# A change to a kernel

A Trainium2 kernel in raw Bass. Each change is traced through the code before it is run; then its result is given, and at the end why.

## The inputs

From the reference program:

~~~python
D_MODEL = 1024
BATCH = 1
SEQ = 512
DEPTH = 1
D_CONV = D_MODEL
CONV_A_WIDTH = 3
EXPAND = 2
D_INNER = EXPAND * D_MODEL
HEAD_DIM = 64
N_HEADS = D_INNER // HEAD_DIM
N_GROUPS = 4
D_STATE = 128
SSD_CONV_WIDTH = 4
CHUNK = 128
D_XBC = D_INNER + 2 * N_GROUPS * D_STATE
D_FF = 2816
FFN_CONV_WIDTH = 3
N_IN = 2 * D_MODEL + 3 * D_CONV + D_INNER + D_XBC + N_HEADS
EPS = 1e-5
DT_MIN = 1e-3
DT_MAX = 1e-1
HGRN_KDIM = 128
HGRN_VDIM = 128
HGRN_HEADS = D_MODEL // HGRN_KDIM
HGRN_WIDTH = HGRN_HEADS * HGRN_KDIM
GLA_CHUNK = 64
SG_CHUNK = 128
SG_GROUP_CH = 128
SG_GROUPS = D_MODEL // SG_GROUP_CH
SG_WIDTH = SG_GROUPS * SG_GROUP_CH
IN_SPLITS = (HGRN_WIDTH, HGRN_WIDTH, HGRN_WIDTH, HGRN_WIDTH, HGRN_WIDTH,
             SG_WIDTH, SG_WIDTH, SG_WIDTH, D_MODEL, D_MODEL)
IN_WIDTH = 5 * HGRN_WIDTH + 3 * SG_WIDTH + 2 * D_MODEL
RMS_EPS = 1e-6
LN_EPS = 1e-5
LB_FLOOR = 1e-20
_drawn_inputs = setup_inputs
def setup_inputs(seed=0):
    out = dict(first_inputs(seed))
    for name, value in second_inputs(seed + 1).items():
        if name != "x":
            out[name + "_2"] = value
    return out
def setup_inputs(seed=0):
    import zlib
    import numpy as np
    out = dict(_drawn_inputs(seed))
    spreads = {}
    factors = {'ssd_conv_b': 3.712,
     'd_skip': 7.921,
     'ssd_norm_w': 5.303,
     'norm_ffn_w': 3.828,
     'ffn_conv_b': 5.904,
     'gnorm_w_2': 4.373,
     'ln_w_2': 6.084,
     'ln_b_2': 30.778,
     'b_s_2': 2.825}
    for name, (base, spread) in spreads.items():
        noise = np.random.default_rng([zlib.crc32(name.encode()), seed]).standard_normal(out[name].shape)
        drawn = base * np.exp(spread * noise) if base else spread * noise
        out[name] = __import__('jax').numpy.asarray(drawn.astype(out[name].dtype))
    for name, factor in factors.items():
        out[name] = (out[name] * factor).astype(out[name].dtype)
    return out
~~~

## The kernel

This version passes the check below. Parts that the changes do not touch are left out, as marked.

~~~python
from contextlib import ExitStack
import numpy as np
import concourse.bass as bass
from concourse import mybir
P = 128
T = 512
D = 1024
KT = D // P
D_INNER = 2 * D
HEADS = 32
HEAD_DIM = 64
GROUPS = 4
# ... lines 13 to 15 left out
FT = D_FF // P
NCH = T // P
# ... lines 18 to 32 left out
Q2, FF2, FB2, I2, GA2, U2, V2, GB2, MA2, MB2 = (D * k for k in range(10))
# ... lines 34 to 41 left out
NPAR = sum(c for _, c in PARAMS)
PHASES = [
    ("conv_a", 2, 12, 12, 0), ("dt", 1, 1, 1, 0), ("gate_a", 2, 4, 4, 0), ("w_a_out", 2, 4, 0, 4),
# ... lines 45 to 52 stand in the diff
        self.name, self.iters, self.blocks, self.atiles, self.dtiles = phase
def spans():
    out, n, a, d = {}, 0, 0, 0
# ... lines 56 to 61 stand in the diff
def build(nc, x_in, wall, par_in, consts_in, masks_in, ws_in, bs_in, out):
    ctx = ExitStack()
    with ctx:
        base = [-(-nc.sbuf_base // 64) * 64]
        def place(name, shape, dtype, at):
            return nc.alloc_sbuf_tensor_at(name, shape, dtype, offset=at)
        def fixed(name, shape, dtype):
            size = int(np.prod(shape[1:])) * (1 if dtype == U8 else 4)
            at = base[0]
            base[0] += -(-size // 64) * 64
            return place(name, shape, dtype, at)
# ... lines 73 to 95 left out
        F = base[0]
        free = nc.sbuf_usable_end - F
        K = 1024
# ... lines 99 to 149 left out
        SA = place("SA", [P, KT, T], F32, F + 16 * K)
        R = place("R", [P, 5, T], F32, F + 32 * K)
        Kd = place("Kd", [P, 2, T], F32, F + 42 * K)
        G = place("G", [P, 2, T], F32, F + 46 * K)
        v_tok = place("v_tok", [P, NCH, P], F32, F + 50 * K)
        att = place("att", [P, 2, T], F32, F + 52 * K)
        XL = place("XL", [P, 4, T], F32, F + 56 * K)
        Sd = place("Sd", [P, 2, NCH - 1, P], F32, F + 80 * K)
        k_tok = place("k_tok", [P, NCH - 1, P], F32, F + 83 * K)
        tot = place("tot", [P, 2, NCH], F32, F + 84 * K + 512)
        dtot = place("dtot", [P, 2, NCH], F32, F + 84 * K + 544)
        rsum = place("rsum", [P, T // BOTTOM], F32, F + 84 * K + 1024)
        resets = place("resets", [P, T], F32, F + 86 * K)
# ... lines 163 to 169 left out
        ps = [ctx.enter_context(nc.psum_tensor(f"bank{k}", [P, T], F32)) for k in range(8)]
        accA, accD, side = ps[0:2], ps[2:4], ps[4:8]
        landed = [sem(f"landed{s}") for s in range(RING)]
        hi_done, lo_done, block_done = sem("hi_done"), sem("lo_done"), sem("block_done")
        evacA, evacD = sem("evacA"), sem("evacD")
# ... lines 175 to 181 left out
        c_ready, c_used, c_silu = sem("conv_ready"), sem("conv_used"), sem("conv_silu")
# ... lines 183 to 193 left out
        r_used, l_ln, l_k, l_floor, v_turned, v_taken = (
            sem(f"hg_{k}") for k in "used ln k floor vturned vtaken".split())
        x_diff, x_exp, x_pair, x_mm, x_put = (sem(f"hg_{k}") for k in "diff exp pair mm put".split())
        e_diff, e_exp, e_mul, k_turned, k_taken, st_mm, st_done = (
            sem(f"hg_{k}") for k in "ediff eexp emul kturned ktaken stmm stdone".split())
        o_mm, o_sq, o_stat, o_rstd, ya_split, n_split = (
            sem(k) for k in "o_mm o_sq o_stat o_rstd ya_split n_split".split())
        block = ctx.enter_context(nc.Block())
        class Chain:
            def __init__(self, eng, s):
                self.eng, self.s, self.base, self.per, self.i, self.k = eng, s, 0, 0, 0, 0
            def __call__(self, ins):
                self.k += 1
                ins.then_inc(self.s, 1)
                self.eng.wait_ge(self.s, self.i * self.per + (self.base + self.k))
        def loop(eng, span, body, chain=None, per=0):
            rolled = span.name in ROLLED
# ... lines 211 to 220 stand in the diff
            else:
                for i in range(span.iters):
                    body(i)
            if chain:
                chain.per = chain.i = 0
        def blk(span, i, c):
            return i * span.blocks + (span.n0 + c)
        def tile_at(t, k, n=1):
            return t[:, bass.ds(k, n)] if not isinstance(k, int) else t[:, k:k + n]
        def one(t, k):
            if isinstance(k, int):
                return t[:, k]
            return t[:, bass.ds(k, 1)].rearrange("p o t -> p (o t)")
        def col(name, k):
            if isinstance(k, int):
# ... lines 236 to 255 left out
        def _(pe):
            pe.sem_inc(block_done, RING)
            pe.sem_inc(s_y, 2)
            def wblock(span, i, c, moving, acc, kts=range(KT), at=0, start=True, stop=True):
                xh, xl = moving
                slot = (span.n0 + c) % RING
                pe.wait_ge(lo_done, blk(span, i, c) + 1)
                kts = list(kts)
                for k in kts:
                    for j, (w, x) in enumerate(((w_high, xh), (w_high, xl), (w_low, xh))):
                        ins = pe.matmul(acc[:], w[:, slot, k], x[:, at + k],
                                        start=start and k == kts[0] and j == 0,
                                        stop=stop and k == kts[-1] and j == 2)
                ins.then_inc(block_done, 1)
            def freeA(span, i, t):
                pe.wait_ge(evacA, i * span.atiles + (span.a0 + t + 1))
# ... lines 272 to 276 left out
            def plainA(name, moving):
                span = SPANS[name]
                def body(i):
                    for c in range(span.blocks):
                        freeA(span, i, c)
                        wblock(span, i, c, moving, accA[(span.a0 + c) % 2])
                loop(pe, span, body)
            def plainD(name, moving):
                span = SPANS[name]
                def body(i):
                    for c in range(span.blocks):
                        freeD(span, i, c)
                        wblock(span, i, c, moving, accD[(span.d0 + c) % 2])
                loop(pe, span, body)
            U = (u_high, u_low)
# ... lines 292 to 368 left out
            def body(i):
                for gg in range(2):
                    ssd_group(i, gg)
# ... lines 372 to 380 left out
            def body(i):
                for t in range(2):
                    freeD(span, i, t)
                    for half in range(2):
                        pe.wait_ge(y_split, (half + 1) * KT)
                        wblock(span, i, 2 * t + half, (y_high, y_low), accD[(span.d0 + t) % 2],
                               at=half * KT, start=half == 0, stop=half == 1)
# ... lines 388 to 395 left out
            def body(i):
                for t in range(4):
                    freeD(span, i, t)
                    for part in range(3):
                        wblock(span, i, 3 * t + part, (f_high, f_low), accD[(span.d0 + t) % 2],
                               kts=range(KT) if part < 2 else range(3 * KT - FT, KT),
                               at=part * KT if part < 2 else FT - KT, start=part == 0, stop=part == 2)
# ... lines 403 to 415 left out
            def body(i):
# ... lines 417 to 427 left out
                for c in range(span.blocks):
                    freeA(span, i, c)
                    wblock(span, i, c, U, accA[(span.a0 + c) % 2])
# ... lines 431 to 436 left out
                        ins = pe.transpose(side[1][:, n * P:(n + 1) * P], vn[:, c % 2, n * P:(n + 1) * P], ident)
                    ins.then_inc(vn_turned, 1)
                mix(3)
# ... lines 440 to 457 stand in the diff
                        d, lev = n // 6, n % 6
                        x = XL[:, n % 3]
                        for c in range(NCH):
# ... lines 461 to 464 left out
                                o = side[n % 2][:, c * P // 2:(c + 1) * P // 2].rearrange("p (b t) -> p b t", t=h)
                                ins = pe.matmul(o, x[:, cs], q, start=True, stop=True)
                            else:
# ... lines 468 to 473 stand in the diff
                        if d == 0:
                            pe.wait_ge(v_taken, h1 + 1)
                        else:
                            pe.wait_ge(st_done, h2 + 1)
                        for n in range(NCH - 1):
# ... lines 479 to 484 stand in the diff
                            ins = pe.matmul(side[2][:, n * P:(n + 1) * P], k_tok[:, n], v_tok[:, c], start=True, stop=True)
                        ins.then_inc(st_mm, 1)
                    pe.wait_ge(x_put, h12 + 14)
                    pe.wait_ge(st_done, h2 + 2)
                    pe.wait_ge(e_mul, i * 8 + (4 * hh + 4 + 1))
                    for c in range(NCH):
# ... lines 491 to 493 left out
                        ins = pe.matmul(o, v_tok[:, c], att[:, 1, cs], start=False, stop=False)
                        if c > 0:
                            ins = pe.matmul(o, Sd[:, 0, c - 1], XL[:, 0, cs], start=False, stop=c == NCH - 1)
# ... lines 497 to 505 stand in the diff
            pe.wait_ge(n_split, KT)
            plainD("w_out", (n_high, u_low))
            stat(4)
        @block.scalar
        def _(act):
            act.sem_inc(evacA, 2)
            act.sem_inc(s_exp, 4)
            act.sem_inc(o_rstd, 1)
            link = Chain(act, astep)
            def high(n, slot, turn):
                if isinstance(n, int) and n >= NBLK:
# ... lines 517 to 519 left out
                act.activation(w_high[:, slot], raw[:, slot], ACT.Copy).then_inc(hi_done, 1)
            def ahead(span, i, c):
                n = span.n0 + c + AHEAD
                high(blk(span, i, c + AHEAD), n % RING, i * (span.blocks // RING) + n // RING)
            def evac(span, i, c, t, out, func=ACT.Copy, **kw):
                act.wait_ge(block_done, blk(span, i, c) + (1 + RING))
                rows = kw.pop("rows", P)
                act.activation(out, accA[(span.a0 + t) % 2][0:rows], func, **kw).then_inc(evacA, 1)
            def norm_root(n, scale, bias):
                act.wait_ge(s_stat, n + 1)
                act.activation((root if n == 0 else root_late)[:], side[0][:], ACT.Sqrt, scale=scale, bias=bias).then_inc(s_root, 1)
# ... lines 531 to 535 left out
            def body(i):
                for c in range(span.blocks):
                    j = c // 3
                    ahead(span, i, c)
                    act.wait_ge(a_used, i * 4 + (j + 1))
                    evac(span, i, c, c, stage[:, j % 2, c % 3])
# ... lines 542 to 546 left out
            act.wait_ge(evacA, 2 + span.a0 + 1)
            link(act.activation(dtw[:, 4], dtw[:, 3], ACT.Abs))
            link(act.activation(dtw[:, 4], dtw[:, 4], ACT.Exp, scale=-1.0))
            act.activation(dtw[:, 4], dtw[:, 4], ACT.Ln, bias=1.0).then_inc(d_ln, 1)
            act.activation(dsmall[:, 0, 0:1], par[0:HEADS, PCOL["a_log"]:PCOL["a_log"] + 1], ACT.Exp).then_inc(d_ln, 1)
            act.wait_ge(d_acum, 1)
            act.activation(dtw[:, 2], dtw[:, 2], ACT.Exp).then_inc(d_exp, 1)
            act.activation(dsmall[:, 0, 4:8], dtw[:, 1, P - 1::P], ACT.Exp).then_inc(d_exp, 1)
            span = SPANS["gate_a"]
            def body(i):
                for c in range(span.blocks):
                    ahead(span, i, c)
                    evac(span, i, c, c, one(M, i * 4 + c), ACT.Sigmoid)
            loop(act, span, body)
            span = SPANS["w_a_out"]
            def body(i):
                for c in range(span.blocks):
                    ahead(span, i, c)
            loop(act, span, body)
            span = SPANS["ssd"]
            def body(i):
                for gg in range(2):
                    r10, e0 = i * 20 + 10 * gg, i * 12 + 6 * gg
                    def silu(e):
                        act.wait_ge(c_ready, e0 + (e + 1))
                        t = (Bc[:], Cc[:], xs[:, 0], xs[:, 1], xs[:, 0], xs[:, 1])[e]
                        act.activation(t, t, ACT.Silu).then_inc(c_silu, 1)
                    def head(h):
                        hh = i * 16 + (8 * gg + h)
                        act.wait_ge(s_seg, hh + 1)
                        act.wait_ge(s_y, hh + 1)
                        act.activation(cexp[:, h % 2], side[h % 2][:], ACT.Exp).then_inc(s_exp, 1)
                        act.wait_ge(s_min, hh + 1)
                        act.activation(seg[:, h % 2], seg[:, h % 2], ACT.Exp).then_inc(s_exp, 1)
                    for c in range(10):
# ... lines 582 to 584 left out
                        act.wait_ge(c_used, r10 + (c + 1))
# ... lines 586 to 591 left out
            for g in range(GROUPS):
                act.wait_ge(g_stat, g + 1)
                act.activation(groot[:, g], side[g][:], ACT.Sqrt, scale=1.0 / (D_INNER // GROUPS),
                               bias=eps[:, 0:1]).then_inc(g_root, 1)
            def body(i):
                for c in range(span.blocks):
                    ahead(span, i, c)
                    evac(span, i, c, c, one(sig_s, i * 4 + c), ACT.Sigmoid)
# ... lines 600 to 602 left out
                def body(i):
                    for c in range(span.blocks):
                        ahead(span, i, c)
# ... lines 606 to 610 left out
            def body(i):
                for c in range(span.blocks):
                    ahead(span, i, c)
                    j = c // 2
                    if c % 2 == 0:
                        act.wait_ge(f_used, i * 4 + (2 * j + 1))
                        evac(span, i, c, c, h1_raw[:])
                    else:
                        act.wait_ge(f_conv, i * 2 + (j + 1))
                        act.activation(h1_conv[:], h1_conv[:], ACT.Silu).then_inc(f_silu, 1)
                        act.wait_ge(f_used, i * 4 + (2 * j + 2))
                        evac(span, i, c, c, h3_raw[:])
# ... lines 623 to 627 left out
            act.activation(lbc[:, 1], lbc[:, 1], ACT.Exp).then_inc(lb_a, 1)
            act.wait_ge(lb_v, 2)
            act.activation(lbc[:, 1], lbc[:, 1], ACT.Ln).then_inc(lb_a, 1)
            act.activation(lbc[:, 2], lbc[:, 2], ACT.Ln).then_inc(lb_a, 1)
            def evac_all(name, out, func):
                span = SPANS[name]
                def body(i):
                    for c in range(span.blocks):
                        ahead(span, i, c)
                        evac(span, i, c, c, one(out, i * span.blocks + c), func)
                loop(act, span, body)
            evac_all("sg_v", VG, ACT.Gelu_apprx_tanh)
            act.wait_ge(v_mean, 1)
            act.activation(ln_a[:], side[0][:], ACT.Copy, scale=1.0 / D).then_inc(v_mu, 1)
            evac_all("sg_u", UG, ACT.Gelu_apprx_tanh)
            act.wait_ge(v_var, 1)
            act.activation(ln_a[:], side[0][:], ACT.Sqrt, scale=1.0 / D, bias=eps[:, 2:3]).then_inc(v_root, 1)
            span = SPANS["sg_gb"]
            def body(i):
                for c in range(span.blocks):
                    ahead(span, i, c)
                    act.wait_ge(gs_used, i * 4 + (c + 1))
                    evac(span, i, c, c, vn[:, c % 2], ACT.Silu)
# ... lines 651 to 656 stand in the diff
            def body(i):
# ... lines 658 to 699 stand in the diff
            norm_root(4, 1.0 / D, eps[:, 1:2])
        @block.vector
        def _(dve):
            dve.sem_inc(evacD, 2)
            dve.sem_inc(a_used, 2)
            dve.sem_inc(c_used, 2)
            dve.sem_inc(s_taken, 1)
            dve.sem_inc(s_ytaken, 1)
            link = Chain(dve, vstep)
            tt, stt, ts, cp = dve.tensor_tensor, dve.scalar_tensor_tensor, dve.tensor_scalar, dve.tensor_copy
            def low(n, slot):
                if isinstance(n, int) and n >= NBLK:
                    return
                dve.wait_ge(hi_done, n + 1)
                tt(w_low[:, slot], raw[:, slot], w_high[:, slot].bitcast(F32), ALU.subtract).then_inc(lo_done, 1)
            def ahead(span, i, c):
                low(blk(span, i, c + AHEAD), (span.n0 + c + AHEAD) % RING)
            def split(value, high, lowp, done):
                link(cp(high, value))
                tt(lowp, value, high.bitcast(F32), ALU.subtract).then_inc(done, 1)
# ... lines 720 to 755 left out
            def body(i):
                for c in range(span.blocks):
# ... lines 758 to 760 left out
                    if c % 3 == 1:
                        dve.wait_ge(evacA, i * 12 + (span.a0 + 3 + c))
                        link(tt(conv_p[:], st[:, 0], st[:, 1], ALU.mult))
                        link(causal(conv_o[:], conv_p[:], [col("conv_a_w", i * 4 + (k * KT + j)) for k in range(3)]))
                    if c % 3 == 2:
                        dve.wait_ge(evacA, i * 12 + (span.a0 + 3 + c))
# ... lines 767 to 782 left out
            tt(dec.rearrange("h (c t) -> h c t", t=P), a4[:, :, P - 1:P].to_broadcast([HEADS, NCH, P]), a4,
               ALU.subtract).then_inc(d_acum, 1)
# ... lines 785 to 792 left out
            def body(i):
                for c in range(span.blocks):
                    ahead(span, i, c)
# ... lines 796 to 798 left out
            cp(decay_b[:].rearrange("p c h -> p (c h)"), side[1][:, 0:NCH * HEADS]).then_inc(d_tok, 1)
            span = SPANS["w_a_out"]
            def body(i):
                for c in range(span.blocks):
                    ahead(span, i, c)
                    dve.wait_ge(block_done, blk(span, i, c) + (1 + RING))
                    m = one(M, i * 4 + c)
                    dve.wait_ge(evacA, 2 + span.a0)
                    tt(m, m, accD[(span.d0 + c) % 2][:], ALU.mult).then_inc(evacD, 1)
            loop(dve, span, body)
            span = SPANS["ssd"]
            dve.wait_ge(d_tok, 1)
            def body(i):
                for gg in range(2):
# ... lines 813 to 815 left out
                    def conv(e):
                        xt = g + (2 * KT if e == 0 else 2 * KT + GROUPS) if e < 2 else r4 + (e - 2)
                        out = (Bc[:], Cc[:], xs[:, 0], xs[:, 1], xs[:, 0], xs[:, 1])[e]
# ... lines 819 to 825 stand in the diff
                        ins.then_inc(s_taken, 1)
                        taken[0] += 1
                        dve.wait_ge(s_taken, r8 + (taken[0] + 1))
                    def turned():
                        dve.wait_ge(s_turned, r8 + (taken[0] + 1))
                    def take_x(j):
                        dve.wait_ge(c_silu, i * 12 + (6 * gg + 2 + j + 1))
                        link(ts(one(Y, r4 + j), xs[:, j % 2], col("d_skip", r4 + j), None, ALU.mult))
                        turned()
                        src = side[3][:].rearrange("p (c h d) -> p c h d", c=NCH, d=HEAD_DIM)
                        for which, dst, n in ((2, xdec, NCH - 1), (0, xdt, NCH)):
                            for c in range(n):
                                h0 = r8 + 2 * j
                                w = tok[:, which, c, bass.ds(h0, 2)] if not isinstance(h0, int) else tok[:, which, c, h0:h0 + 2]
# ... lines 840 to 844 left out
                    def head(h):
                        hh = i * 16 + (8 * gg + h)
                        dve.wait_ge(s_exp, i * 32 + (16 * gg + 2 * h + 1 + 4))
                        dve.wait_ge(s_y, hh + 1)
# ... lines 849 to 857 left out
                    def take_y(j):
                        dve.wait_ge(s_y, i * 16 + (8 * gg + 2 * j + 1 + 3))
                        y = one(Y, r4 + j)
                        tt(y, y, side[2][:], ALU.add).then_inc(s_ytaken, 1)
                        dve.wait_ge(s_ytaken, r4 + (j + 2))
                        dve.wait_ge(evacA, i * 20 + (span.a0 + 10 * gg + 6 + j + 3))
# ... lines 864 to 871 left out
                        ins.then_inc(c_used, 1)
                        dve.wait_ge(c_used, r10 + (6 + j + 3))
                    for c in range(10):
                        ahead(span, i, 10 * gg + c)
                        if c == 0:
# ... lines 877 to 879 left out
                            cp(pick[:, gg], src.bitcast(F32)).then_inc(s_pick, 1)
# ... lines 881 to 910 left out
                    dve.sem_inc(g_sq, 1)
            loop(dve, span, body, link, 78)
            span = SPANS["gate_s"]
            def body(i):
                for c in range(span.blocks):
                    ahead(span, i, c)
                    g = i * 2 + c // 2
                    if c % 2 == 0:
                        dve.wait_ge(g_root, g + 1)
                        link(dve.reciprocal(one(groot, g), one(groot, g)))
                    for k in (2 * (c % 2), 2 * (c % 2) + 1):
                        y = one(Y, i * 8 + 4 * (c // 2) + k)
                        link(stt(y, y, col("ssd_norm_w", i * 8 + 4 * (c // 2) + k), one(groot, g), ALU.mult, ALU.mult))
# ... lines 924 to 929 left out
            def body(i):
                for c in range(span.blocks):
                    ahead(span, i, c)
                    if c % 2:
                        j = i * 2 + c // 2
                        dve.wait_ge(block_done, blk(span, i, c) + (1 + RING))
                        tt(sums[:], one(sig_s, j), accD[(span.d0 + c // 2) % 2][:], ALU.mult).then_inc(evacD, 1)
                        dve.wait_ge(evacD, i * 2 + (span.d0 + c // 2 + 3))
                        link(tt(one(M, j), one(M, j), sums[:], ALU.add))
                        split(one(M, j), one(m_high, j), one(m_low, j), m_split)
                        dve.wait_ge(m_split, j + 1)
            loop(dve, span, body, link, 4)
            def residual(name, square):
                span = SPANS[name]
                per = span.blocks // span.dtiles
                def body(i):
                    for c in range(span.blocks):
                        ahead(span, i, c)
                        if c % per == per - 1:
                            t = c // per
                            j = i * span.dtiles + t
                            x = one(X, j)
                            dve.wait_ge(block_done, blk(span, i, c) + (1 + RING))
                            tt(x, x, accD[(span.d0 + t) % 2][:], ALU.add).then_inc(evacD, 1)
                            dve.wait_ge(evacD, i * span.dtiles + (span.d0 + t + 3))
                            link(tt(square[:], x, x, ALU.mult))
                            link(tt(sums[:], sums[:], square[:], ALU.add))
                link(dve.memset(sums[:], 0.0))
                loop(dve, span, body, link, 2 * span.dtiles)
                dve.sem_inc(s_sq, 1)
# ... lines 960 to 972 left out
            dve.sem_inc(f_used, 2)
            def body(i):
                for c in range(span.blocks):
                    ahead(span, i, c)
                    j = i * 2 + c // 2
                    dve.wait_ge(evacA, i * 4 + (span.a0 + c + 3))
                    if c % 2 == 0:
                        taps = [col("ffn_conv_w", i * 2 + (k * FT + c // 2)) for k in range(3)]
                        link(causal(h1_conv[:], h1_raw[:], taps, col("ffn_conv_b", j)))
                        dve.sem_inc(f_conv, 1)
                        dve.sem_inc(f_used, 1)
# ... lines 984 to 996 left out
            dve.sem_inc(s_sq, 1)
            normed_late(3, "norm_w_2", 2 * KT, (u_high, u_low))
            lbr = par[:, PCOL["lower_bounds_2"]:PCOL["lower_bounds_2"] + 2 * KT]
            tt(lbc[:, 1], lbr, lbr, ALU.subtract).then_inc(lb_v, 1)
# ... lines 1001 to 1005 left out
            ts(lbc[:, 2], lbc[:, 0], LB_FLOOR, 2.0 ** 40, ALU.max, ALU.mult).then_inc(lb_v, 1)
# ... lines 1007 to 1012 left out
            def body(i):
                for c in range(span.blocks):
                    ahead(span, i, c)
                    dve.wait_ge(evacA, i * 4 + (span.a0 + c + 3))
                    link(tt(sums[:], sums[:], one(VG, i * 4 + c), ALU.add))
            loop(dve, span, body, link, 4)
            dve.sem_inc(v_sum, 1)
# ... lines 1020 to 1022 left out
            def body(i):
                for c in range(span.blocks):
                    ahead(span, i, c)
                    v = one(VG, i * 4 + c)
                    link(tt(v, v, ln_a[:], ALU.subtract))
                    link(tt(ln_b[:], v, v, ALU.mult))
                    link(tt(sums[:], sums[:], ln_b[:], ALU.add))
            loop(dve, span, body, link, 12)
            dve.sem_inc(v_sq, 1)
# ... lines 1032 to 1034 left out
            dve.sem_inc(gs_used, 2)
            def body(i):
                for c in range(span.blocks):
                    ahead(span, i, c)
                    v, u = one(VG, i * 4 + c), one(UG, i * 4 + c)
                    link(stt(v, v, col("ln_w_2", i * 4 + c), ln_a[:], ALU.mult, ALU.mult))
                    dve.wait_ge(evacA, i * 4 + (span.a0 + c + 3))
                    tt(u, u, vn[:, c % 2], ALU.mult).then_inc(gs_used, 1)
                    dve.wait_ge(gs_used, i * 4 + (c + 3))
            loop(dve, span, body, link, 4)
            span = SPANS["mb"]
            dve.sem_inc(b_split, 1)
            def body(i):
# ... lines 1048 to 1053 left out
                for c in range(span.blocks):
                    ahead(span, i, c)
                    j = i * 4 + c
                    ts(vn[:, c % 2], one(VG, j), col("ln_b_2", j), None, ALU.add).then_inc(vn_done, 1)
# ... lines 1058 to 1060 left out
                    cp(vt[:, c % 2].rearrange("p c t -> p (c t)"), side[1][:]).then_inc(vt_done, 1)
                finish(3)
            loop(dve, span, body, link, 8)
            def scale(name, dst):
                span = SPANS[name]
                def body(i):
                    for c in range(span.blocks):
                        ahead(span, i, c)
                        m = one(dst, i * 4 + c)
# ... lines 1070 to 1114 stand in the diff
                    def halves(t, h):
                        return t.rearrange("p (b u t) -> p b u t", u=2, t=h)
                    def diff(n):
                        d, lev = n // 6, n % 6
                        g, x = G[:, d], XL[:, n % 3]
                        if n >= 3:
                            dve.wait_ge(x_mm, h12 + (n - 2))
                        if lev < 5:
# ... lines 1123 to 1125 left out
                            tt(xh[:, :, 0], ref, gh[:, :, 0], ALU.subtract)
                            tt(xh[:, :, 1], gh[:, :, 1], ref, ALU.subtract).then_inc(x_diff, 1)
                        else:
                            gb = g.rearrange("p (b t) -> p b t", t=BOTTOM)
                            link(tt(rsum[:], gb[:, :, 1], gb[:, :, 2], ALU.add))
                            stt(x.rearrange("p (b t) -> p b t", t=BOTTOM),
                                rsum[:].rearrange("p (b o) -> p b o", o=1).to_broadcast([P, T // BOTTOM, BOTTOM]),
                                -0.5, gb, ALU.mult, ALU.add).then_inc(x_diff, 1)
                    def pair(n):
# ... lines 1135 to 1143 left out
                        else:
                            tt(x, x, Q if d == 0 else key, ALU.mult)
                            tt(XL[:, 3], XL[:, 3], key if d == 0 else Q, ALU.mult).then_inc(x_pair, 1)
                    def put(n):
# ... lines 1148 to 1150 left out
                        dve.sem_inc(x_clear, 1)
                        at = sum(T // 2 for _ in range(lev))
                        size = T // 2 if lev < 5 else T
                        mask = masks[:, d, at:at + size]
# ... lines 1155 to 1163 left out
                    for n in range(12):
                        if n + 1 < 12:
                            diff(n + 1)
# ... lines 1167 to 1172 stand in the diff
                        tt(XL[:, 2 * d + 1].rearrange("p (c t) -> p c t", t=P),
                           tot[:, d].rearrange("p (c o) -> p c o", o=1).to_broadcast([P, NCH, P]), gt,
                           ALU.subtract).then_inc(e_diff, 1)
                    for d in range(2):
                        a, b = (Q, Kd[:, 0]) if d == 0 else (Kd[:, 1], Q)
# ... lines 1178 to 1184 stand in the diff
                        dve.wait_ge(st_mm, h2 + (d + 1))
                        order = (0, 1, 2) if d == 0 else (2, 1, 0)
                        for k, n in enumerate(order):
                            st = side[2][:, n * P:(n + 1) * P]
                            if k == 0:
                                ins = cp(Sd[:, d, n], st)
                            else:
                                c = n if d == 0 else n + 1
                                ins = stt(Sd[:, d, n], Sd[:, d, order[k - 1]], dtot[:, d, c:c + 1], st, ALU.mult, ALU.add)
                            if k < 2:
                                link(ins)
                        ins.then_inc(st_done, 1)
                    dve.wait_ge(o_mm, h1 + 1)
                    link(cp(head_o[:], side[3][:]))
# ... lines 1199 to 1208 stand in the diff
            span = SPANS["proj_a"]
            def body(i):
                for c in range(span.blocks):
                    ahead(span, i, c)
                    j = i * 4 + c
                    dve.wait_ge(block_done, blk(span, i, c) + (1 + RING))
                    tt(sums[:], one(SA, j), accD[(span.d0 + c) % 2][:], ALU.mult).then_inc(evacD, 1)
                    dve.wait_ge(evacD, i * 4 + (span.d0 + c + 3))
                    link(tt(sums[:], sums[:], one(M2, j), ALU.add))
                    split(sums[:], one(n_high, j), one(u_low, j), n_split)
                    dve.wait_ge(n_split, j + 1)
            loop(dve, span, body, link, 8)
            residual("w_out", norm_e)
            normed_late(4, "final_norm_w_2", 0)
            dve.sem_inc(s_fin, 1)
# ... lines 1224 to 1251 left out
def weight_stream(w):
# ... lines 1253 to 1255 left out
    def cut(m, start, j, k0=0):
        return [m[k0 * P:(k0 + KT) * P, start + j * P:start + (j + 1) * P].reshape(KT, P, P).transpose(1, 0, 2)]
    w_in, out = w["w_in"][0], []
    for j in range(KT):
        for at in (C_A, V_A, B_A):
# ... lines 1261 to 1268 left out
        for at in (XBC, Z):
            for j in range(4):
                out += cut(w_in, at, 4 * g + j)
    for j in range(KT):
        out += cut(w_in, GATE_S, j)
    for j in range(KT):
        out += cut(w["w_s_out"][0], 0, j) + cut(w["w_s_out"][0], 0, j, KT)
    for j in range(KT):
        out += cut(w["w_o"][0], 0, j)
    for j in range(FT):
        out += cut(w["w_up"][0], 0, j) + cut(w["w_up"][0], D_FF, j)
    for j in range(KT):
        out += cut(w["w_down"][0], 0, j) + cut(w["w_down"][0], 0, j, KT) + cut(w["w_down"][0], 0, j, FT - KT)
    w2 = w["w_in_2"][0]
    for at in (V2, U2, GB2, MB2):
        for j in range(KT):
            out += cut(w2, at, j)
# ... lines 1286 to 1293 stand in the diff
    return out
def kernel(**inputs):
    import concourse.bacc as bacc
# ... lines 1297 to 1301 left out
    for name, n in PARAMS:
# ... lines 1303 to 1306 left out
        elif name == "d_skip":
# ... lines 1308 to 1327 left out
~~~

## The check

Each version is built for the chip and then run in the instruction-level simulator with its race detector on. The run must end, and the outputs must be finite and agree with the reference within bounds. A version can fail by a data race, a semaphore race, a deadlock, NaN or inf, wrong values, a read of memory that it has not written, or a refusal by the build. The simulator fills memory that was never written with NaN and refuses most reads of bytes that still belong to an earlier tile.

## Change 1, to the kernel above

~~~diff
--- before.py
+++ after.py
@@ -45,8 +45,14 @@
     ("ssd", 2, 20, 20, 0), ("gate_s", 2, 4, 4, 0), ("w_s_out", 4, 4, 0, 2), ("w_o", 2, 4, 0, 4),
     ("w_up", 11, 4, 4, 0), ("w_down", 2, 12, 0, 4),
     ("sg_v", 2, 4, 4, 0), ("sg_u", 2, 4, 4, 0), ("sg_gb", 2, 4, 4, 0), ("mb", 2, 4, 4, 0), ("proj_b", 2, 4, 0, 4),
-    ("gla", 4, 12, 12, 0), ("proj_a", 2, 4, 0, 4), ("w_out", 2, 4, 0, 4),
+    ("gla_first", 1, 3, 3, 0), ("gla", 4, 12, 12, 0), ("proj_a", 2, 4, 0, 4), ("w_out", 2, 4, 0, 4),
 ]
+PE_AT = {"start": (0,), "gate": (1, 2), 2: (3,), 7: (4,), "out": (5,)}
+HI_AT = {"start": (0, 1), "gate": (2,), 3: (3,), 8: (4,), "edges": (5,)}
+EVAC_AT = {"gate": (0, 1, 2), 5: (3,), 10: (4,), "out": (5,)}
+LO_AT = {"start": (0, 1), "gate": (2,), 3: (3,), 8: (4,), "edges": (5,)}
+def last_head(i, hh):
+    return isinstance(i, int) and i * 2 + hh == KT - 1
 class Span:
     def __init__(self, n0, a0, d0, phase):
         self.n0, self.a0, self.d0 = n0, a0, d0
@@ -56,6 +62,8 @@
     for ph in PHASES:
         out[ph[0]] = Span(n, a, d, ph)
         n, a, d = n + ph[1] * ph[2], a + ph[1] * ph[3], d + ph[1] * ph[4]
+        if ph[0] == "gla":
+            n, a = n - 3, a - 3
     return out, n
 ROLLED = [name for name, iters, *_ in PHASES if iters > 1 and name != PHASES[-1][0]]
 SPANS, NBLK = spans()
@@ -211,10 +219,16 @@
             if chain:
                 chain.base, chain.k, chain.per = chain.base + chain.k, 0, per
             if rolled:
-                with eng.Fori(0, span.iters) as i:
+                last = span.name == "gla"
+                with eng.Fori(0, span.iters - last) as i:
                     if chain:
                         chain.i = i
                     body(i)
+                if last:
+                    if chain:
+                        assert chain.k == per, (span.name, chain.k, per)
+                        chain.i, chain.k = span.iters - 1, 0
+                    body(span.iters - 1)
                 if chain:
                     assert chain.k == per, (span.name, chain.k, per)
                     chain.base, chain.k = chain.base + span.iters * per, 0
@@ -440,18 +454,23 @@
             loop(pe, span, body)
             pe.wait_ge(b_split, KT + 1)
             plainD("proj_b", (b_high, b_low))
+            plainA("gla_first", U)
             span = SPANS["gla"]
             def body(i):
                 for hh in range(2):
                     h12, h2, h1 = i * 24 + 12 * hh, i * 4 + 2 * hh, i * 2 + hh
-                    for c in range(6):
-                        freeA(span, i, 6 * hh + c)
-                        wblock(span, i, 6 * hh + c, U, accA[(span.a0 + 6 * hh + c) % 2])
-                    pe.wait_ge(evacA, i * 12 + (span.a0 + 6 * hh + 3 + 3))
+                    def blocks_at(place):
+                        for c in PE_AT.get(place, ()):
+                            if c < 3 or not last_head(i, hh):
+                                freeA(span, i, 6 * hh + c)
+                                wblock(span, i, 6 * hh + c, U, accA[(span.a0 + 6 * hh + c) % 2])
+                    blocks_at("start")
+                    pe.wait_ge(evacA, i * 12 + (span.a0 + 6 * hh - 1 + 3))
                     pe.wait_ge(o_rstd, i * 4 + (2 * hh + 1))
                     for n in range(NCH):
                         ins = pe.transpose(side[2][:, n * P:(n + 1) * P], R[:, 3, n * P:(n + 1) * P], ident)
                     ins.then_inc(v_turned, 1)
+                    blocks_at("gate")
                     for n in range(12):
                         pe.wait_ge(x_pair, h12 + (n + 1))
                         pe.wait_ge(x_put, h12 + (n + 1))
@@ -468,6 +487,7 @@
                                 key, query = (XL[:, 3], x) if d == 0 else (x, XL[:, 3])
                                 ins = pe.matmul(side[n % 2][:, cs], key[:, cs], query[:, cs], start=True, stop=True)
                         ins.then_inc(x_mm, 1)
+                        blocks_at(n)
                     for d in range(2):
                         src = XL[:, 1] if d == 0 else XL[:, 2]
                         pe.wait_ge(e_mul, i * 8 + (4 * hh + 2 * d + 1 + 2))
@@ -479,6 +499,7 @@
                             c = n if d == 0 else n + 1
                             ins = pe.transpose(side[2][:, n * P:(n + 1) * P], src[:, c * P:(c + 1) * P], ident)
                         ins.then_inc(k_turned, 1)
+                        blocks_at("edge%d" % d)
                         pe.wait_ge(k_taken, h2 + (d + 1))
                         for n in range(NCH - 1):
                             c = n if d == 0 else n + 1
@@ -497,9 +518,9 @@
                         if c < NCH - 1:
                             ins = pe.matmul(o, Sd[:, 1, c], XL[:, 3, cs], start=False, stop=True)
                     ins.then_inc(o_mm, 1)
+                    blocks_at("out")
                     pe.wait_ge(o_sq, h1 + 1)
                     pe.matmul(side[2][:], ones, head_s[:], start=True, stop=True).then_inc(o_stat, 1)
-            pe.sem_inc(o_stat, 0) if False else None
             loop(pe, span, body)
             pe.wait_ge(ya_split, KT)
             plainD("proj_a", (ya_high, ya_low))
@@ -651,6 +672,12 @@
             loop(act, span, body)
             evac_all("mb", M2, ACT.Sigmoid)
             only_ahead("proj_b")
+            span = SPANS["gla_first"]
+            for c in range(3):
+                ahead(span, 0, c)
+                if c == 0:
+                    act.wait_ge(r_used, 1)
+                evac(span, 0, c, c, R[:, (0, 1, 3)[c]])
             span = SPANS["gla"]
             lcol = lambda k, d, i, hh: (lbc[:, k, bass.ds(i * 2 + (d * KT + hh), 1)] if not isinstance(i, int)
                                         else lbc[:, k, i * 2 + d * KT + hh:i * 2 + d * KT + hh + 1])
@@ -658,42 +685,64 @@
                 for hh in range(2):
                     h2, h5 = i * 4 + 2 * hh, i * 10 + 5 * hh
                     h12 = i * 24 + 12 * hh
-                    for c in range(6):
-                        ahead(span, i, 6 * hh + c)
-                        if c < 5:
-                            act.wait_ge(r_used, h5 + (c + 1))
-                            evac(span, i, 6 * hh + c, 6 * hh + c, R[:, c], ACT.Silu if c in (2, 4) else ACT.Copy)
-                        else:
-                            evac(span, i, 6 * hh + c, 6 * hh + c, one(SA, i * 2 + hh), ACT.Sigmoid)
-                        if c == 1:
-                            for d in range(2):
-                                act.wait_ge(evacA, i * 12 + (span.a0 + 6 * hh + d + 3))
-                                if d == 0:
-                                    act.wait_ge(e_mul, i * 8 + (4 * hh + 1))
-                                link(act.activation(G[:, d], R[:, d], ACT.Abs))
-                                link(act.activation(G[:, d], G[:, d], ACT.Exp, scale=-1.0))
-                                act.activation(G[:, d], G[:, d], ACT.Ln, bias=1.0).then_inc(l_ln, 1)
-                            for d in range(2):
-                                act.wait_ge(l_k, h2 + (d + 1))
-                                act.activation(Kd[:, d], Kd[:, d], ACT.Exp, bias=lcol(1, d, i, hh)).then_inc(l_floor, 1)
-                                link(act.activation(XL[:, d], G[:, d], ACT.Abs, bias=lcol(4, d, i, hh)))
-                                link(act.activation(XL[:, d], XL[:, d], ACT.Exp, scale=-1.0))
-                                act.activation(XL[:, d], XL[:, d], ACT.Ln, bias=1.0).then_inc(l_floor, 1)
+                    def aheads_at(place):
+                        for c in HI_AT.get(place, ()):
+                            if c < 3 or not last_head(i, hh):
+                                ahead(span, i, 6 * hh + c)
+                    def evacs_at(place):
+                        for c in EVAC_AT.get(place, ()):
+                            if c >= 3 and last_head(i, hh):
+                                continue
+                            if c == 0:
+                                act.wait_ge(e_mul, i * 8 + (4 * hh + 1))
+                            elif c == 1:
+                                act.wait_ge(r_used, i * 2 + (hh + 1))
+                            elif c == 3 or c == 4:
+                                act.wait_ge(l_k, h2 + (c - 2))
+                            elif c == 5:
+                                act.wait_ge(v_turned, i * 2 + (hh + 1))
+                            dst = one(SA, i * 2 + hh) if c == 2 else R[:, (2, 4, None, 0, 1, 3)[c]]
+                            func = (ACT.Silu, ACT.Silu, ACT.Sigmoid, ACT.Copy, ACT.Copy, ACT.Copy)[c]
+                            evac(span, i, 6 * hh + c, 6 * hh + c, dst, func)
+                    aheads_at("start")
+                    for d in range(2):
+                        act.wait_ge(evacA, i * 12 + (span.a0 + 6 * hh + d))
+                        if d == 0:
+                            act.wait_ge(e_mul, i * 8 + (4 * hh + 1))
+                        link(act.activation(G[:, d], R[:, d], ACT.Abs))
+                    for d in range(2):
+                        link(act.activation(G[:, d], G[:, d], ACT.Exp, scale=-1.0))
+                    for d in range(2):
+                        act.activation(G[:, d], G[:, d], ACT.Ln, bias=1.0).then_inc(l_ln, 1)
+                    aheads_at("gate")
+                    for d in range(2):
+                        act.wait_ge(l_k, h2 + (d + 1))
+                        act.activation(Kd[:, d], Kd[:, d], ACT.Exp, bias=lcol(1, d, i, hh)).then_inc(l_floor, 1)
+                        link(act.activation(XL[:, d], G[:, d], ACT.Abs, bias=lcol(4, d, i, hh)))
+                        link(act.activation(XL[:, d], XL[:, d], ACT.Exp, scale=-1.0))
+                    for d in range(2):
+                        act.activation(XL[:, d], XL[:, d], ACT.Ln, bias=1.0).then_inc(l_floor, 1)
+                    evacs_at("gate")
                     for n in range(12):
                         act.wait_ge(x_diff, h12 + (n + 1))
                         x = XL[:, n % 3]
                         if n % 6 == 5:
                             link(act.activation(XL[:, 3], x, ACT.Exp, scale=-1.0))
                         act.activation(x, x, ACT.Exp).then_inc(x_exp, 1)
+                        aheads_at(n)
+                        evacs_at(n)
                     for d in range(2):
                         act.wait_ge(e_diff, h2 + (d + 1))
                         act.activation(dtot[:, d], tot[:, d], ACT.Exp).then_inc(e_exp, 1)
                         act.activation(XL[:, 2 * d], G[:, d], ACT.Exp).then_inc(e_exp, 1)
                         act.activation(XL[:, 2 * d + 1], XL[:, 2 * d + 1], ACT.Exp).then_inc(e_exp, 1)
+                    aheads_at("edges")
+                    evacs_at("edges")
                     act.wait_ge(o_stat, i * 2 + (hh + 1))
                     act.activation(head_s[:], side[2][:], ACT.Ln, scale=1.0 / P, bias=eps[:, 1:2]).then_inc(o_rstd, 1)
                     act.wait_ge(o_rstd, i * 4 + (2 * hh + 2))
                     act.activation(head_s[:], head_s[:], ACT.Exp, scale=-0.5).then_inc(o_rstd, 1)
+                    evacs_at("out")
             loop(act, span, body, link, 20)
             only_ahead("proj_a")
             only_ahead("w_out")
@@ -819,7 +868,6 @@
                         dve.wait_ge(evacA, i * 20 + (span.a0 + 10 * gg + e + 3))
                         taps = [col("ssd_conv_w", xt + k * (D_XBC // P)) for k in range(4)]
                         link(causal(out, raw_x[:, e % 2], taps, col("ssd_conv_b", xt)))
-                        dve.nop().then_inc(c_used, 1) if False else None
                         dve.sem_inc(c_used, 1)
                         dve.sem_inc(c_ready, 1)
                     def took(ins):
@@ -1070,45 +1118,43 @@
                         dve.wait_ge(block_done, blk(span, i, c) + (1 + RING))
                         tt(m, m, accD[(span.d0 + c) % 2][:], ALU.mult).then_inc(evacD, 1)
                 loop(dve, span, body)
-            dve.wait_ge(evacA, 2 + SPANS["gla"].a0)
+            dve.wait_ge(evacA, 2 + SPANS["gla_first"].a0)
             scale("proj_b", M2)
             span = SPANS["gla"]
             link(dve.memset(att[:], 0.0))
             link(dve.memset(resets[:], 1.0))
             link(dve.memset(resets[:, 0::P], 0.0))
-            dve.sem_inc(r_used, 5)
+            dve.sem_inc(r_used, 1)
+            for c in range(3):
+                ahead(SPANS["gla_first"], 0, c)
             dve.sem_inc(x_put, 2)
             dve.sem_inc(e_mul, 1)
-            dve.sem_inc(o_rstd, 0) if False else None
             def gcol(k, d, i, hh):
                 n = i * 2 + (d * KT + hh)
                 return lbc[:, k, n:n + 1] if isinstance(n, int) else lbc[:, k, bass.ds(n, 1)]
             def body(i):
                 for hh in range(2):
                     h12, h2, h1, h5 = i * 24 + 12 * hh, i * 4 + 2 * hh, i * 2 + hh, i * 10 + 5 * hh
-                    for c in range(6):
-                        ahead(span, i, 6 * hh + c)
-                        if c == 1:
-                            for d in range(2):
-                                dve.wait_ge(l_ln, h2 + (d + 1))
-                                link(stt(G[:, d], R[:, d], 0.0, G[:, d], ALU.min, ALU.subtract))
-                                if d == 0:
-                                    link(tt(Kd[:, d], G[:, d], R[:, d], ALU.subtract))
-                                else:
-                                    link(tt(Kd[:, d], G[:, d], R[:, d], ALU.subtract))
-                                dve.sem_inc(r_used, 1)
-                                dve.sem_inc(l_k, 1)
-                        if c == 2:
-                            for d in range(2):
-                                dve.wait_ge(l_floor, i * 8 + (4 * hh + 2 * d + 2))
-                                link(stt(XL[:, d], G[:, d], gcol(3, d, i, hh), XL[:, d], ALU.max, ALU.add))
-                                link(ts(XL[:, d], XL[:, d], gcol(1, d, i, hh), None, ALU.add))
-                                link(dve.tensor_tensor_scan(G[:, d], resets[:], XL[:, d], 0.0, ALU.mult, ALU.add))
-                                link(cp(tot[:, d], G[:, d, P - 1::P]))
-                                if d == 1:
-                                    link(tt(G[:, 1], G[:, 1], XL[:, 1], ALU.subtract))
-                            dve.wait_ge(evacA, i * 12 + (span.a0 + 6 * hh + 2 + 3))
-                            link(ts(R[:, 2], R[:, 2], float(P) ** -0.5, None, ALU.mult))
+                    def aheads_at(place):
+                        for c in LO_AT.get(place, ()):
+                            if c < 3 or not last_head(i, hh):
+                                ahead(span, i, 6 * hh + c)
+                    aheads_at("start")
+                    for d in range(2):
+                        dve.wait_ge(l_ln, h2 + (d + 1))
+                        link(stt(G[:, d], R[:, d], 0.0, G[:, d], ALU.min, ALU.subtract))
+                        tt(Kd[:, d], G[:, d], R[:, d], ALU.subtract).then_inc(l_k, 1)
+                    aheads_at("gate")
+                    for d in range(2):
+                        dve.wait_ge(l_floor, i * 8 + (4 * hh + d + 3))
+                        link(stt(XL[:, d], G[:, d], gcol(3, d, i, hh), XL[:, d], ALU.max, ALU.add))
+                        link(ts(XL[:, d], XL[:, d], gcol(1, d, i, hh), None, ALU.add))
+                        link(dve.tensor_tensor_scan(G[:, d], resets[:], XL[:, d], 0.0, ALU.mult, ALU.add))
+                        link(cp(tot[:, d], G[:, d, P - 1::P]))
+                        if d == 1:
+                            link(tt(G[:, 1], G[:, 1], XL[:, 1], ALU.subtract))
+                    dve.wait_ge(evacA, i * 12 + (span.a0 + 6 * hh + 3))
+                    link(ts(R[:, 2], R[:, 2], float(P) ** -0.5, None, ALU.mult))
                     dve.wait_ge(v_turned, h1 + 1)
                     cp(v_tok[:].rearrange("p c t -> p (c t)"), side[2][:]).then_inc(v_taken, 1)
                     Q = R[:, 2]
@@ -1167,6 +1213,7 @@
                         pair(n)
                         if n:
                             put(n - 1)
+                        aheads_at(n)
                     put(11)
                     for d in range(2):
                         gt = G[:, d].rearrange("p (c t) -> p c t", t=P)
@@ -1178,7 +1225,7 @@
                         dve.wait_ge(e_exp, i * 12 + (6 * hh + 3 * d + 3))
                         tt(XL[:, 2 * d], XL[:, 2 * d], a, ALU.mult).then_inc(e_mul, 1)
                         tt(XL[:, 2 * d + 1], XL[:, 2 * d + 1], b, ALU.mult).then_inc(e_mul, 1)
-                    dve.sem_inc(r_used, 2) if False else None
+                    aheads_at("edges")
                     for d in range(2):
                         dve.wait_ge(k_turned, h2 + (d + 1))
                         cp(k_tok[:].rearrange("p c t -> p (c t)"), side[2][:, 0:(NCH - 1) * P]).then_inc(k_taken, 1)
@@ -1199,10 +1246,10 @@
                     tt(head_s[:], head_o[:], head_o[:], ALU.mult).then_inc(o_sq, 1)
                     dve.wait_ge(o_rstd, i * 4 + (2 * hh + 3))
                     link(stt(head_o[:], head_o[:], col("gnorm_w_2", 0), head_s[:], ALU.mult, ALU.mult))
-                    dve.wait_ge(evacA, i * 12 + (span.a0 + 6 * hh + 4 + 3))
+                    dve.wait_ge(evacA, i * 12 + (span.a0 + 6 * hh + 1 + 3))
                     link(tt(one(Ya, h1), head_o[:], R[:, 4], ALU.mult))
-                    dve.sem_inc(r_used, 3)
-            loop(dve, span, body, link, 46)
+                    dve.sem_inc(r_used, 1)
+            loop(dve, span, body, link, 42)
             for k in range(KT):
                 split(Ya[:, k], ya_high[:, k], ya_low[:, k], ya_split)
             dve.wait_ge(ya_split, KT)
@@ -1286,8 +1333,11 @@
     for j in range(KT):
         out += cut(w["w_proj_b_2"][0], 0, j)
     for j in range(KT):
-        for at in (FF2, FB2, Q2, I2, GA2, MA2):
-            out += cut(w2, at, j)
+        if j == 0:
+            out += cut(w2, FF2, 0) + cut(w2, FB2, 0) + cut(w2, I2, 0)
+        out += cut(w2, Q2, j) + cut(w2, GA2, j) + cut(w2, MA2, j)
+        if j < KT - 1:
+            out += cut(w2, FF2, j + 1) + cut(w2, FB2, j + 1) + cut(w2, I2, j + 1)
     for name in ("w_proj_a_2", "w_out_2"):
         for j in range(KT):
             out += cut(w[name][0], 0, j)
~~~

### Trace

1. The hunks, in order.
 - PHASES gains `gla_first` (1 trip, 3 blocks, 3 A tiles). The `*_AT` tables and `last_head` are new.
 - `spans()` subtracts 3 from n and a after `gla`.
 - `loop` peels the last `gla` trip.
 - PE: `plainA("gla_first", U)`, blocks spread by `blocks_at`, and the v wait becomes `6 * hh - 1 + 3`.
 - ACT: three evacuations into R[0], R[1], R[3], then `aheads_at`/`evacs_at`; the gate work is reordered, with new waits on e_mul, r_used, l_k and v_turned.
 - DVE: r_used goes from 5 per head to 1, l_k moves onto the Kd op, the l_floor threshold changes, and chain per is 42.
 - `weight_stream` is reordered. Dead `if False` lines go.

2. Block numbering. Let N be gla_first.n0. Then gla.n0 = N+3, and 48 blocks would end at N+51; the subtraction gives N+48. The last head (i=3, hh=1, since 3*2+1 = KT-1) skips c=3,4,5, leaving 45 in `gla`, so N+3+45 = N+48. A tiles obey the same sum, and NBLK is unchanged. Trips 0..2 have a register `i`, so `last_head` is False there, correctly. All three engines skip the same blocks.

3. Weight order. The stream is FF0,FB0,I0, then per j: Q,GA,MA,FF(j+1),FB(j+1),I(j+1). Destinations `R[:, (2, 4, None, 0, 1, 3)[c]]` with SA at c=2 give Q→R2 Silu, GA→R4 Silu, MA→SA Sigmoid, FF→R0, FB→R1, I→R3. The first three go to `(0,1,3)`. The same pairs as in the old loop, and j=7 emits no next triple.

4. Peeled loop. `Fori(0, 4 - True)` runs 0..2. The chain sets `i=3, k=0`, so its targets are 3*per+base+k, and base then grows by 4*per. ACT links per head: Abs 2, Exp 2, XL Abs/Exp 4, two at n%6==5; 10, twice is 20. DVE per head: stt 2, gate 4+5, Q 1, rsum 2, state 4, head_o copy, stt, Ya 3; 21, twice is 42. The old count had two linked Kd ops more, 46. `lcol`, `gcol` and `one` all have an integer branch.

5. Is evacA off by one? It starts at 2, so tile t is out at t+3. The v transposes need the previous triple's last tile, a0+6hh-1: target a0+6hh+2, as written. FF and FB need tiles -3 and -2: targets a0+6hh and +1, which is `6 * hh + d`. DVE waits +3 for Q (tile 0) and `1 + 3` for GA (tile 1). At i=2 the 24 added matches two trips of 12. Bank choice is `(a0+c) % 2` on both PE and ACT, and 12 per trip keeps parity.

6. Could R be overwritten early?
 - R0/R1 are rewritten at n=5 and n=10, waiting l_k h2+1 and h2+2. l_k now rides on `tt(Kd[:, d], G[:, d], R[:, d], ...)`, the last printed reader of R[d]; the earlier stt is linked, and ACT's Abs is linked too.
 - R3 waits v_turned h+1, the completion of its transposes.
 - R2 waits e_mul 4h+1: one initial plus four per head, the last being the multiply by Q.
 - R4 waits r_used h+1, incremented after the linked Ya product.
 Each lifetime is closed by its own semaphore. R's first write in gla_first waits r_used 1, given after the proj_b products and the linked memsets.

7. Gate order. Per head ACT increments l_floor on Kd0, Kd1, Ln XL0, Ln XL1: counts 1..4. DVE waits 4h+d+3, i.e. 3 and 4, covering both Kd writes and the right Ln. Does DVE overwrite G[d] under an ACT reader? The Abs of G[d] is linked before Ln XL[d], so no. For l_ln, each Ln follows linked Exps, and DVE touches only G[d] whose Ln has counted.
 G's new write waits e_mul 4h+1, which follows the e_exp reads of the old G. XL is written after ACT has passed the previous o_stat, which PE issued after the o_mm matmuls.

8. side[2]. The v transposes now start earlier, but still wait o_rstd 2h+1: initial 1 plus both increments of every earlier head. The Ln that reads side[2] is therefore complete. For head 0, the earlier mix phase is behind `pe.wait_ge(b_split, KT + 1)`.

9. Do the staggered blocks form a cycle? The values of RING and AHEAD are in left-out lines; `span.blocks // RING` on phases of 4 suggests a divisor of 4. Taking RING 4, AHEAD 3 as the tightest, `ahead(c)` needs block c-1 done.
 - Start: ahead 0 needs the previous block 5, issued at PE "out"; ahead 1 needs block 0, whose freeA needs the previous tile 4, evacuated at n=10.
 - Gate: ahead 2 needs block 1, whose freeA needs the previous tile 5, evacuated at ACT "out". Block 2 needs tile 0, evacuated after ahead 2 with no dependence back.
 - n=3: ahead 3 needs block 2. Block 3 follows matmul 2 and needs tile 1, already out; ACT reads it at n=5.
 - Block 4 follows matmul 7 and is read at n=10. Block 5 needs tile 3, out at n=5.
 With AHEAD 1, low for blocks 2,3,4,5 comes from start, gate, n=3 and n=8, each before PE wants it. DVE waits on hi_done at the same places where ACT issues highs, and diff(n+1) is issued before `aheads_at(n)`. No cycle.

10. Transition. ACT does ahead 0, then waits r_used 1, which DVE gives after `scale("proj_b")`. That needs lows already issued and PE's proj_b blocks, not ACT's next work. DVE then runs three lows, matched by three ACT highs. The last head's aheads 0..2 reach into proj_a, where `only_ahead` and the products continue at N+48. `2 + SPANS["gla_first"].a0` still covers every mb tile in M2.

11. Is SA for head 7 ordered before proj_a? Its evacuation (tile 2) precedes ACT's x_exp and o_rstd instructions. The Trainium skill's PSUM page says the ScalarE queue is strict FIFO, and PE waits `ya_split` before proj_a. DVE has waited o_rstd after all of these, and ACT has since waited on o_stat, which depends on its later results. The tile lies well before the x_exp chain, so DVE's read comes after it in that chain.

12. Left-out lines: the DMA ring loop, `high`'s own waits, and parts of pair/put. Block totals and slot arithmetic they could rely on are unchanged. The riskiest new access is the mid-head rewrite of R[0]/R[1], closed by l_k on the Kd subtraction. No printed line yields a fault, so the forecast is a pass, with the hidden ring constants as the residual risk.

Verdict before the run: it passes the check (chance of passing: 87 in 100).

### Result

The version passed the check.

## Why change 1 passed

A near version deadlocked:

~~~text
DeadlockException: Deadlock detected!
simulate(): machine quiescent with 7 timeline(s) still parked — deadlock:
  The program has branches, so an instruction said to be still to come may never run.
  Core 0: DVE is stuck at I-12313 (TensorTensor, kernel.py:1250): evacA (Sem107) is 207 and must be >= 209. Everything found on this core that adds to it has run; ACT I-7024 (Activation, kernel.py:548) is the last in program order.
  Core 0: ACT is stuck at I-7098 (Activation, kernel.py:541): block_done (Sem106) is 273 and must be >= 274. PE I-4685 (Matmult, kernel.py:280) would add 1, but comes 27 instructions after I-4650, where PE is stuck; 11 more instructions would add to it.
[cut]
~~~

From that version to this one:

~~~diff
--- before.py
+++ after.py
@@ -1247,5 +1247,5 @@
                     dve.wait_ge(o_rstd, i * 4 + (2 * hh + 3))
                     link(stt(head_o[:], head_o[:], col("gnorm_w_2", 0), head_s[:], ALU.mult, ALU.mult))
-                    dve.wait_ge(evacA, i * 12 + (span.a0 + 6 * hh + 4 + 3))
+                    dve.wait_ge(evacA, i * 12 + (span.a0 + 6 * hh + 1 + 3))
                     link(tt(one(Ya, h1), head_o[:], R[:, 4], ALU.mult))
                     dve.sem_inc(r_used, 1)
~~~

The easiest place to break is the readiness wait on `R[:, 4]`. In the new stream GA is tile 1 of each head's six: `EVAC_AT` puts c=1 at "gate", and `R[:, (2, 4, None, 0, 1, 3)[c]]` sends it to R[4]. `evacA` starts at 2, so tile t is out at t+3, and `6 * hh + 1 + 3` is exact.

The near version kept the old `6 * hh + 4 + 3`. For heads 0 to 6 that only asked for more: tile 4 had left at n=10. In the last head `last_head` drops tiles 3 to 5. The A tiles before `gla` sum to 160, so at i=3, hh=1 the near wait asks 160+36+6+4+3 = 209. The evacuations end at 2+160+45 = 207, the two numbers in the message, and no later phase has A tiles. The present line asks 206.

ACT's stall at `block_done` 273 of 274 is downstream. 221+3+45 = 269 blocks precede `proj_a`, and with RING 4 the 273 means all of them are done. PE is likely held at `ya_split`, which DVE would feed, though the message does not print its wait. The deciding rule comes from the code: a threshold must be reachable with the increments of the shortened last trip. R[4]'s reuse is held separately by `r_used`, given after the linked Ya product.

On a chip. No chip run of this version is shown, and a pass in the simulator leaves that open.

The trace in hindsight. The forecast was right. Steps 3 and 5 decided it: GA goes to R[4] as tile 1, and DVE waits `1 + 3`. Step 2 gave the 45 blocks that make the last head short, but no step put the last-head threshold beside the final count: 206 against 207. Step 9 rested on an assumed RING 4 and AHEAD 3. The near run's 273 fits RING 4 with 269 blocks done; AHEAD stays unprinted. The pass settles the open doubt about a ring cycle for the simulated program. Step 12's left-out DMA and pair/put lines were not traced. Step 11's order for SA also held.

To carry over. When a change reorders tiles under a counting semaphore and shortens the last trip, recompute each wait's threshold for the tile it really needs and compare it with the final count of that last trip; a wait that is merely too late in earlier trips can be unreachable there.
